# A change to a kernel

A Trainium2 kernel in raw Bass. Each change is traced through the code before it is run; then its result is given, and at the end why.

## The inputs

From the reference program:

~~~python
D_MODEL = 1024
BATCH = 1
SEQ = 256
DEPTH = 2
HEAD_DIM = 64
HEADS_PER_GROUP = 4
ATTN_GROUPS = ((128, 1), (512, 4), (2048, 16))
N_GROUPS = len(ATTN_GROUPS)
ATTN_HEADS = HEADS_PER_GROUP * N_GROUPS
QKV_W = ATTN_HEADS * HEAD_DIM
ATTN_OUT_W = HEADS_PER_GROUP * HEAD_DIM
CONV_W = D_MODEL
CONV_K = 31
D_FF = 2816
ROPE_THETA = 10000.0
EPS = 1e-6
N_BRANCH = 2
N_IN = 3 * QKV_W + 2 * CONV_W + N_BRANCH * D_MODEL
SPLITS = (QKV_W, 2 * QKV_W, 3 * QKV_W, 3 * QKV_W + 2 * CONV_W)
N_MOD = 9
NEG_INF = -1e30
kernel_name = "hybrid_dilated_attn_conformer_conv_macaron"
_drawn_inputs = setup_inputs
def setup_inputs(seed: int = 0) -> dict:
    key = jax.random.key(seed)
    ks = jax.random.split(key, 20)
    f32 = jnp.float32
    nrm = lambda k, shape, scale: (jax.random.normal(k, shape, f32) * scale)
    return {
        "x": nrm(ks[0], (BATCH, SEQ, D_MODEL), 1.0),
        "c": nrm(ks[1], (BATCH, D_MODEL), 1.0),
        "ada_w": nrm(ks[2], (DEPTH, D_MODEL, N_MOD * D_MODEL), 0.5 * D_MODEL ** -0.5),
        "ada_b": nrm(ks[3], (DEPTH, N_MOD * D_MODEL), 0.02),
        "norm_g": 1.0 + nrm(ks[4], (DEPTH, 3, D_MODEL), 0.02),
        "ffn_wg": nrm(ks[5], (DEPTH, 2, D_MODEL, D_FF), D_MODEL ** -0.5),
        "ffn_wu": nrm(ks[6], (DEPTH, 2, D_MODEL, D_FF), D_MODEL ** -0.5),
        "ffn_wd": nrm(ks[7], (DEPTH, 2, D_FF, D_MODEL), D_FF ** -0.5),
        "w_in": nrm(ks[8], (DEPTH, D_MODEL, N_IN), D_MODEL ** -0.5),
        "attn_wo": nrm(ks[9], (DEPTH, ATTN_OUT_W, D_MODEL), ATTN_OUT_W ** -0.5),
        "conv_w": nrm(ks[10], (DEPTH, CONV_K, CONV_W), CONV_K ** -0.5),
        "conv_b": nrm(ks[11], (DEPTH, CONV_W), 0.02),
        "conv_ln_g": 1.0 + nrm(ks[12], (DEPTH, CONV_W), 0.02),
        "conv_ln_b": nrm(ks[13], (DEPTH, CONV_W), 0.02),
        "conv_wo": nrm(ks[14], (DEPTH, CONV_W, D_MODEL), CONV_W ** -0.5),
        "w_out": nrm(ks[15], (DEPTH, D_MODEL, D_MODEL), D_MODEL ** -0.5),
        "final_g": 1.0 + nrm(ks[16], (D_MODEL,), 0.02),
    }
def setup_inputs(seed=0):
    import zlib
    import numpy as np
    out = dict(_drawn_inputs(seed))
    spreads = {}
    factors = {'ada_b': 2.75,
     'norm_g': 7.876,
     'conv_b': 29.986,
     'conv_ln_g': 57.306,
     'conv_ln_b': 51.159,
     'final_g': 8.21}
    for name, (base, spread) in spreads.items():
        noise = np.random.default_rng([zlib.crc32(name.encode()), seed]).standard_normal(out[name].shape)
        drawn = base * np.exp(spread * noise) if base else spread * noise
        out[name] = __import__('jax').numpy.asarray(drawn.astype(out[name].dtype))
    for name, factor in factors.items():
        out[name] = (out[name] * factor).astype(out[name].dtype)
    return out
~~~

## The kernel

This version passes the check below. Parts that the changes do not touch are left out, as marked.

~~~python
import itertools
from contextlib import ExitStack
import concourse.bass as bass
from concourse import mybir
ALU = mybir.AluOpType
ACT = mybir.ActivationFunctionType
AX = mybir.AxisListType
F32 = mybir.dt.float32
F32R = mybir.dt.float32r
BF16 = mybir.dt.bfloat16
P = 128
D = 1024
T = 256
DEPTH = 2
KC = D // P
TT = T // P
FF = 2816
NJ = FF // 256
HD = 64
HPG = 4
NG = 3
# ... lines 22 to 26 left out
GROUPS = 3 * DEPTH
NORMS = GROUPS + 1
PW = 2048
FFN_PANELS = 3 * NJ
M_U, M_QK, M_V0, M_V1, M_G, M_AO, M_G3, M_CO, M_WO = 0, 8, 14, 16, 17, 23, 24, 26, 30
MIX_PANELS = 34
LAYER_PANELS = 2 * FFN_PANELS + MIX_PANELS
PANELS = DEPTH * LAYER_PANELS
# ... lines 35 to 41 stand in the diff
    return p < FIRST_WHOLE or p % LAYER_PANELS - FFN_PANELS in WHOLE
SPLIT_PANELS = [p for p in range(PANELS) if not is_whole(p)]
def splits(p):
    return sum(q < p for q in SPLIT_PANELS)
def ffn_base(f):
    return (f // 2) * LAYER_PANELS + (f % 2) * (FFN_PANELS + MIX_PANELS)
def mix_base(l):
    return l * LAYER_PANELS + FFN_PANELS
# ... lines 50 to 67 stand in the diff
            n = ADA_AT[f + 1] - ADA_AT[f]
            return ADA_AT[f] + min(n, -(-n * i // 24))
    return ADA_AT[0]
C_ADAB, C_NG, C_CW = 0, 9 * KC, 12 * KC
C_CB = C_CW + TAPS * KC
C_LG, C_LB = C_CB + KC, C_CB + 2 * KC
C_LAYER = C_CB + 3 * KC
NPAR = DEPTH * C_LAYER
def decoder_program(nc, x_in, c_row, g_row, params, rope, ident, mask, ada_w, weights, out):
    with ExitStack() as ctx:
        base = (nc.sbuf_base + 31) // 32 * 32
        top = [base]
        def at(offset, name, shape, dt=F32):
            return nc.alloc_sbuf_tensor_at(name, shape, dt, offset=offset)
# ... lines 82 to 92 left out
        def sem(name):
            return ctx.enter_context(nc.semaphore(name))
        raw_at = room(RAW * PW * 4)
        raw = at(raw_at, "raw", [P, RAW, PW])
# ... lines 97 to 99 left out
        hF = sb("hF", [P, KC, T])
        hA_at = room(2 * KC * T * 4, 0)
        hA_hi = at(hA_at, "hA_hi", [P, KC, T], F32R)
        hA_lo = at(hA_at + KC * T * 4, "hA_lo", [P, KC, T], F32R)
        c_bc = sb("c_bc", [P, D])
        gate_bc = sb("gate_bc", [P, D])
        par = sb("par", [P, NPAR])
        mods = sb("mods", [P, GROUPS, 3 * KC])
        modb = sb("modb", [P, GROUPS, 2 * KC])
        gs = sb("gs", [P, GROUPS, KC])
        gcol = sb("gcol", [P, GROUPS, KC])
        mask_all = sb("mask_all", [P, TT * NG * T + P], BF16)
        mask_sb = mask_all[:, 0:TT * NG * T].rearrange("p (q g t) -> p q g t", q=TT, g=NG)
        rope_sb = sb("rope_sb", [P, 2, TT, HD])
        ident_sb = sb("ident_sb", [P, P])
# ... lines 115 to 117 left out
        ssq = sb("ssq", [P, TT])
        std = sb("std", [P, TT])
        rstd = sb("rstd", [P, TT])
# ... lines 121 to 142 left out
        xn_h = at(att_at + 8192, "xn_h", [P, TT, D])
# ... lines 144 to 151 left out
        mid_hi = at(gates_at + 4096, "mid_hi", [P, 2, T], F32R)
        mid_lo = at(gates_at + 6144, "mid_lo", [P, 2, T], F32R)
        end_hi = at(gates_at + 8192, "end_hi", [P, 2, P], F32R)
        end_lo = at(gates_at + 9216, "end_lo", [P, 2, P], F32R)
        product = at(gates_at + 8192, "product", [P, 2, D])
# ... lines 157 to 162 stand in the diff
        ps = ctx.enter_context(nc.psum_tensor("ps", [P, 8, 512], F32))
        S1 = ps[:, 0:2, :].rearrange("p b n -> p (b n)")[:, 0:NG * T].rearrange("p (g t) -> p g t", g=NG)
        S0 = ps[:, 2, 0:NG * P].rearrange("p (g t) -> p g t", g=NG)
        T1 = ps[:, 0:2, :].rearrange("p b n -> p (b n)")[:, 0:6 * P].rearrange("p (g k t) -> p g k t", g=NG, k=TT)
        T0 = S0
# ... lines 168 to 174 stand in the diff
        setup_done, c_ready = sem("setup_done"), sem("c_ready")
        hi_done, lo_done, panel_done = sem("hi_done"), sem("lo_done"), sem("panel_done")
        ada_step, bias_done, mods_done, gcol_done = sem("ada_step"), sem("bias_done"), sem("mods_done"), sem("gcol_done")
        xm_done, x_done, first_done = sem("xm_done"), sem("x_done"), sem("first_done")
        ssq_done, std_done, rstd_done, xn_done = sem("ssq_done"), sem("std_done"), sem("rstd_done"), sem("xn_done")
        hT_done, hf0_done, hf1_done = sem("hT_done"), sem("hf0_done"), sem("hf1_done")
        h_hi_done, h_lo_done = sem("h_hi_done"), sem("h_lo_done")
        half_done, silu_done, mid_done, turn_done = sem("half_done"), sem("silu_done"), sem("mid_done"), sem("turn_done")
        mid_hi_done, mid_lo_done = sem("mid_hi_done"), sem("mid_lo_done")
        sig_done, glu_done, uT_done, cin_done = sem("sig_done"), sem("glu_done"), sem("uT_done"), sem("cin_done")
        rope_mul, rope_done, qT_done, qk_done = sem("rope_mul"), sem("rope_done"), sem("qT_done"), sem("qk_done")
# ... lines 186 to 188 left out
        score_done, max_done, exp_done = sem("score_done"), sem("max_done"), sem("exp_done")
        rden_done, pT_done, probT_done = sem("rden_done"), sem("pT_done"), sem("probT_done")
        pv_done, o_done, oT_done = sem("pv_done"), sem("o_done"), sem("oT_done")
        o_hi_done, o_lo_done = sem("o_hi_done"), sem("o_lo_done")
        ao_done, ya_done = sem("ao_done"), sem("ya_done")
        bn_done, mv_done, ln_std, ln_rstd, ln_xn_done = (
            sem("bn_done"), sem("mv_done"), sem("ln_std"), sem("ln_rstd"), sem("ln_xn_done"))
        bT_done, ln_silu, ln_hi, ln_lo = sem("bT_done"), sem("ln_silu"), sem("ln_hi"), sem("ln_lo")
        co_done, yc_done, y_done, yT_done = sem("co_done"), sem("yc_done"), sem("y_done"), sem("yT_done")
        y_hi_done, y_lo_done = sem("y_hi_done"), sem("y_lo_done")
        final_done = sem("final_done")
# ... lines 200 to 210 stand in the diff
            return xn_q if n in (2, 5) else xn_h
        block = ctx.enter_context(nc.Block())
        @block.sync
        def _(sp):
            def load(p):
                if p >= RAW:
                    sp.wait_ge(panel_done, p - RAW + 1)
                sp.dma_start(raw[:, p % RAW, :], weights[p]).then_inc(raw_in[p % RAW], 16)
            sp.dma_start(c_bc[:], c_row.broadcast_to([P, D])).then_inc(c_in, 16)
            asked = 0
            def load_ada(last):
                nonlocal asked
                for q in range(asked, last):
                    if q >= ADA_RING:
# ... lines 225 to 244 stand in the diff
                    load_ada(min(ada_before(p - 4) + ADA_RING, ADA_AT[1] if p < mix_base(0) else len(ADA)))
            sp.wait_ge(ada_step, len(ADA))
            sp.dma_start(c_bc[:], g_row.broadcast_to([P, D])).then_inc(final_in, 16)
            for tt in range(TT):
                for half in range(2):
                    sp.wait_ge(final_done, 2 * tt + half + 1)
                    c = slice(half * 512, half * 512 + 512)
                    sp.dma_start(out[:, tt, c], xn_h[:, tt, c]).then_inc(out_done, 16)
            sp.wait_ge(out_done, 16 * 4)
# ... lines 254 to 257 left out
        def _(pe):
            hA, hB = (hA_hi, hA_lo), (hB_hi, hB_lo)
            def three(out_ap, stat, mov, start, stop):
                nc.tensor.matmul(out_ap, stat[0], mov[0], start=start, stop=False)
                nc.tensor.matmul(out_ap, stat[0], mov[1], start=False, stop=False)
                return nc.tensor.matmul(out_ap, stat[1], mov[0], start=False, stop=stop)
            def parts(p):
                return w_hi[:, splits(p) % HI, :], w_lo[:, p % RAW, :]
            def ready(p):
                if is_whole(p):
                    pe.wait_ge(raw_in[p % RAW], 16 * (p // RAW + 1))
                else:
                    pe.wait_ge(lo_done, splits(p) + 1)
            def k_half(p, h, tt, b, out_ap, last=None):
                t = slice(tt * P, (tt + 1) * P)
                for i in range(4):
                    k, c = 4 * b + i, slice(512 * i, 512 * i + 512)
                    if is_whole(p):
                        mm = nc.tensor.matmul(out_ap, hF[:, k, t], raw[:, p % RAW, c], start=(k == 0), stop=(k == KC - 1))
                    else:
                        hi, lo = parts(p)
                        mm = three(out_ap, (h[0][:, k, t], h[1][:, k, t]), (hi[:, c], lo[:, c]), k == 0, k == KC - 1)
                if tt == 1:
                    mm.then_inc(panel_done, 1)
                elif last is not None:
                    mm.then_inc(last, 1)
# ... lines 284 to 287 left out
            def two_chunks(p, mids, tt, halves, start, stop, last=None):
                hi, lo = parts(p)
                for half in halves:
                    for kk in range(2):
                        c = slice(kk * D + half * 512, kk * D + half * 512 + 512)
                        mm = three(acc(half, tt), (mids[0][:, kk, :], mids[1][:, kk, :]), (hi[:, c], lo[:, c]),
                                   start and kk == 0, stop and kk == 1)
                if tt == 1 and 1 in halves:
                    mm.then_inc(panel_done, 1)
                elif last is not None and 1 in halves:
# ... lines 298 to 304 stand in the diff
                                                 xn_of(n)[:, tt, k * P:(k + 1) * P], ident_sb[:])
                    mm.then_inc(hT_done, 1)
            def h_ready(n, tt, b):
                pe.wait_ge(h_lo_done, h_at(n, tt, b))
            def gu(j):
                return 4 + 2 * (j % 2)
            def turn(f, j, tts):
# ... lines 312 to 325 stand in the diff
                    for i, (pa, pb) in enumerate(pairs):
                        ready(pa)
                        if i == 0:
                            h_ready(n, tt, 0)
                        k_half(pa, hA, tt, 0, ps[:, banks[i] + tt, :])
                        if i == 1:
                            (between_last if tt else between_first)()
                        ready(pb)
# ... lines 334 to 359 stand in the diff
                j, (pa, pb) = NJ - 1, g[NJ - 1]
                ready(pa)
                k_half(pa, hA, 0, 0, ps[:, gu(j), :])
                turn(f, j - 1, (0, 1))
# ... lines 364 to 376 left out
            def mix(l):
# ... lines 378 to 555 left out
                def y_turn(h):
                    pe.wait_ge(y_done, 4 * l + 2 * h + 2)
                    for c in range(4):
                        for tt in range(TT):
                            k = 4 * h + c
                            mm = nc.tensor.transpose(ps[:, 4 + 2 * h + c // 2, (c % 2) * T + tt * P:(c % 2) * T + (tt + 1) * P],
# ... lines 562 to 579 left out
                w_out(1, 0, 0)
                w_out(1, 1, 0, first_done)
                w_out(0, 1, 1)
# ... lines 583 to 591 stand in the diff
                ffn(2 * l + 1)
        @block.scalar
        def _(act_e):
            def hi(p):
                if p >= PANELS or is_whole(p):
                    return
                s = splits(p)
                act_e.wait_ge(raw_in[p % RAW], 16 * (p // RAW + 1))
                if s >= HI:
                    act_e.wait_ge(panel_done, SPLIT_PANELS[s - HI] + 1)
                nc.scalar.copy(w_hi[:, s % HI, :], raw[:, p % RAW, :]).then_inc(hi_done, 1)
            preloads = itertools.count()
            def preload(func):
                i = next(preloads)
# ... lines 606 to 612 stand in the diff
                                     accum_out=ssq[:, tt:tt + 1]).then_inc(ssq_done, 1)
            def norm_std(n, tt):
                act_e.wait_ge(ssq_done, 2 * n + tt + 1)
# ... lines 616 to 629 stand in the diff
                act_e.wait_ge(gcol_done, g + 1)
                act_e.dma_start(gate_scratch[g], gcol[:, g, :]).then_inc(gate_stored, 16)
            def gate_load(g):
                act_e.wait_ge(gate_stored, 16 * (g + 1))
                if g > 0:
                    act_e.wait_ge(x_done, 4 * g)
# ... lines 636 to 660 stand in the diff
                hi(base + 3)
                norm_full(n, 1)
                norm_hi(n, 1, 0)
                norm_hi(n, 1, 1)
                preload(func)
                hi(base + 4)
# ... lines 667 to 696 stand in the diff
                    if j == 5:
                        gate_store(n)
# ... lines 699 to 716 left out
            def mix(l):
# ... lines 718 to 724 left out
                def conv_input(i):
# ... lines 726 to 728 left out
                    for c in (2 * i, 2 * i + 1):
                        o, b = C_LAYER * l + C_CW + c * TAPS, C_LAYER * l + C_CB + c
                        nc.scalar.activation(work[:, c, :], conv_in[:, c, 0:T], ACT.Identity, bias=par[:, b:b + 1],
                                             scale=par[:, o:o + 1]).then_inc(conv_first, 1)
                def qk_copy(g):
                    for w in range(2):
                        act_e.wait_ge(qT_done, 2 * (NG * l + g) + w + 1)
                        nc.scalar.activation(qkT[:, g, w, :, :], cols(4 + 2 * (g % 2) + w), ACT.Copy,
                                             scale=1.0 if w else HD ** -0.5).then_inc(qk_done, 1)
                def exps(h):
                    for q in range(TT):
                        u = 2 * h + q
                        act_e.wait_ge(max_done, 2 * HPG * l + u + 1)
                        nc.scalar.activation(probs[q][:], S1 if q else S0, ACT.Exp, bias=negmax[:, u:u + 1],
                                             accum_out=den[:, u:u + 1]).then_inc(exp_done, 1)
                def turned(h):
# ... lines 745 to 747 left out
                    nc.scalar.copy(probsT[:, :, 0, 0:P], T0).then_inc(probT_done, 1)
                    act_e.wait_ge(pT_done, 2 * (HPG * l + h) + 2)
                    nc.scalar.copy(probsT[:, :, :, P:T], T1).then_inc(probT_done, 1)
                def gate_copy(i):
                    act_e.wait_ge(panel_done, base + M_G + 2 * i + 2)
                    b = (6, 4)[i]
                    nc.scalar.copy(gates[:, :, 512 * i:512 * i + 512], ps[:, b:b + 2, :]).then_inc(raw_gate_done, 1)
                def o_high():
# ... lines 756 to 761 stand in the diff
                gated(1)
                hi(base + 6)
# ... lines 764 to 815 left out
                for i in range(4):
                    act_e.wait_ge(bT_done, 4 * l + i + 1)
                    for c in range(2):
                        k = 2 * i + c
                        nc.scalar.activation(work[:, k, :], cols(4 + i)[:, c, :], ACT.Silu,
                                             bias=par[:, C_LAYER * l + C_LB + k:C_LAYER * l + C_LB + k + 1],
                                             scale=par[:, C_LAYER * l + C_LG + k:C_LAYER * l + C_LG + k + 1]
# ... lines 823 to 846 left out
                norm_hi(n + 1, 0, 0)
                norm_hi(n + 1, 0, 1)
                hi(end + 2)
            act_e.wait_ge(c_in, 16)
# ... lines 851 to 859 stand in the diff
                ffn(2 * l + 1)
            norm_square(GROUPS, 1)
            norm_std(GROUPS, 1)
        @block.vector
        def _(dve):
            def minus(dst, whole, hi_part):
                return nc.vector.tensor_tensor(dst, whole, hi_part.bitcast(F32), ALU.subtract)
            def lo(p):
                if p >= PANELS or is_whole(p):
                    return
                s = splits(p)
                dve.wait_ge(hi_done, s + 1)
                minus(w_lo[:, p % RAW, :], raw[:, p % RAW, :], w_hi[:, s % HI, :]).then_inc(lo_done, 1)
            def ada(q):
# ... lines 874 to 878 left out
                nc.vector.scalar_tensor_tensor(out=product[:, q % 2, :], in0=ada_raw[:, q % ADA_RING, :], scalar=1.0, in1=c_bc[:],
                                               op0=ALU.mult, op1=ALU.mult,
# ... lines 881 to 887 stand in the diff
                both = modb[:, g, :].rearrange("p (w k) -> p w k", k=KC)
                dve.wait_ge(ada_step, q + 1)
                nc.vector.tensor_tensor(both[:, :, first:last], sums, bias, ALU.add).then_inc(bias_done, 1)
                bias_steps[0] += 1
                dve.wait_ge(bias_done, bias_steps[0])
                o = C_LAYER * (g // 3) + C_NG + (g % 3) * KC
                nc.vector.scalar_tensor_tensor(out=gs[:, g, first:last], in0=both[:, 1, first:last], scalar=1.0,
                                               in1=par[:, o + first:o + last], op0=ALU.add,
                                               op1=ALU.mult).then_inc(mods_done, 1)
# ... lines 897 to 901 left out
            def ada_units(first, last):
                for q in range(first, last):
                    ada(q)
                    g, w, k = ADA[q]
                    if k == KC - 1 and w == 1 and g > 0:
                        finish_norm(g, None, q)
                    elif k == KC - 1 and w == 2:
                        finish_gate(g, q)
            def x_update(b, tt):
# ... lines 911 to 921 left out
                for half in range(2):
                    c = slice(half * 512, half * 512 + 512)
                    dve.wait_ge(xm_done, 4 * b + 2 * tt + half + 1)
                    nc.vector.tensor_tensor(x[:, tt, c], xt[:, half, :], x[:, tt, c], ALU.add).then_inc(x_done, 1)
            def norm_recip(n, tt):
                dve.wait_ge(std_done, 2 * n + tt + 1)
                nc.vector.reciprocal(rstd[:, tt:tt + 1], std[:, tt:tt + 1]).then_inc(rstd_done, 1)
                dve.wait_ge(rstd_done, 2 * n + tt + 1)
            def norm_scale(n, tt):
                norm_recip(n, tt)
# ... lines 932 to 940 stand in the diff
                    op = nc.vector.tensor_scalar(hF[:, k, tt * P:(tt + 1) * P], ps[:, 2 + tt, i * P:(i + 1) * P],
                                                 gs[:, n, k:k + 1], modb[:, n, k:k + 1], ALU.mult, ALU.add)
                op.then_inc(hf1_done, 1)
            def norm_lo(n, tt, b):
                dve.wait_ge(h_hi_done, h_at(n, tt, b))
                t = slice(tt * P, (tt + 1) * P)
                minus(hA_lo[:, 4 * b:4 * b + 4, t], hF[:, 4 * b:4 * b + 4, t],
                      hA_hi[:, 4 * b:4 * b + 4, t]).then_inc(h_lo_done, 1)
            def hidden(f, j, tts):
                u = unit(f, j, tts[0])
# ... lines 951 to 964 stand in the diff
                    minus(lo_part, src, hi_part).then_inc(mid_lo_done, 1)
            def enter(n, base):
                norm_scale(n, 1)
                lo(base + 3)
# ... lines 969 to 972 left out
            def ffn(f):
                base, n, end = ffn_base(f), ffn_norm(f), ffn_base(f) + FFN_PANELS
                def ada_lo(p):
                    if f < 3:
                        ada_units(ada_before(p - 1), ada_before(p))
                    lo(p)
                if f > 0:
                    enter(n, base)
                    hidden(f, 0, (0, 1))
# ... lines 982 to 1000 stand in the diff
                j = NJ - 1
                lo(end - 1)
                mid_low(f, j - 1)
                hidden(f, j, (0,))
# ... lines 1005 to 1018 left out
            def mix(l):
# ... lines 1020 to 1170 left out
                norm_full(n + 1, 0)
                norm_lo(n + 1, 0, 0)
                norm_lo(n + 1, 0, 1)
                x_update(n, 1)
# ... lines 1175 to 1193 stand in the diff
                ffn(2 * l + 1)
            x_update(GROUPS - 1, 1)
            dve.wait_ge(final_in, 16)
            for tt in range(TT):
                norm_recip(GROUPS, tt)
                for half in range(2):
                    c = slice(half * 512, half * 512 + 512)
                    nc.vector.scalar_tensor_tensor(out=xn_h[:, tt, c], in0=x[:, tt, c], scalar=rstd[:, tt:tt + 1],
                                                   in1=c_bc[:, c], op0=ALU.mult, op1=ALU.mult).then_inc(final_done, 1)
def kernel(**inputs):
# ... lines 1204 to 1211 left out
    def rows(v):
        k = v.shape[0] // P
        return v.reshape(k, P, -1).transpose(1, 0, 2)
    def k_halves(w):
        r = rows(w)
        return r[:, 0:4].reshape(P, PW), r[:, 4:8].reshape(P, PW)
    panels = [None] * PANELS
# ... lines 1219 to 1230 stand in the diff
        for i in range(4):
            u = np.concatenate([w[:, u0 + 256 * i:u0 + 256 * i + 256], w[:, u0 + D + 256 * i:u0 + D + 256 * i + 256]], axis=1)
            panels[b + M_U + 2 * i], panels[b + M_U + 2 * i + 1] = k_halves(u)
# ... lines 1234 to 1238 left out
        for i in range(4):
            at = b + (M_G + 2 * i if i < 3 else M_G3)
# ... lines 1241 to 1253 left out
    parts = []
# ... lines 1255 to 1261 left out
    params = np.concatenate(parts, axis=1)
    half = HD // 2
# ... lines 1264 to 1266 left out
    rope = np.stack([np.concatenate([cos, cos], axis=1), np.concatenate([-sin, sin], axis=1)]).astype(np.float32)
    rope = rope.reshape(2, TT, P, HD).transpose(2, 0, 1, 3)
    mask = np.zeros((P, TT, NG, T), np.float32)
# ... lines 1270 to 1286 left out
~~~

## The check

Each version is built for the chip and then run in the instruction-level simulator with its race detector on. The run must end, and the outputs must be finite and agree with the reference within bounds. A version can fail by a data race, a semaphore race, a deadlock, NaN or inf, wrong values, a read of memory that it has not written, or a refusal by the build. The simulator fills memory that was never written with NaN and refuses most reads of bytes that still belong to an earlier tile.

## Change 1, to the kernel above

~~~diff
--- before.py
+++ after.py
@@ -35,7 +35,8 @@
 RAW = 6
 HI = 5
 WHOLE = (5, 7, 9, 11, 13, 15, 18, 20, 22, 25)
-FIRST_WHOLE = 4
+FIRST_WHOLE = 2
+FIRST_UNITS = 4
 QUOTA = (0, 0, 0, 0, 12, 11, 11, 11, 11, 11, 4, 11, 4, 11, 4, 16)
 HEAD_QUOTA = ((10, 10, 6), (11, 11, 7), (9, 9, 4), (12, 16, 4))
 def is_whole(p):
@@ -50,18 +51,22 @@
 def gate_panels(f, j):
     b = ffn_base(f)
     if j < 2:
-        return (b + j, b + 2 + j) if f == 0 else (b + 2 * j, b + 2 * j + 1)
+        return b + 2 * j, b + 2 * j + 1
     return b + 3 * j - 1, b + 3 * j
 def down_panel(f, j):
     b = ffn_base(f)
+    if f == 0 and j < 2:
+        return KC + j
     return b + 4 if j == 0 else b + 32 if j == NJ - 1 else b + 3 * j + 4
 ADA = [(0, w, k) for k in range(KC) for w in range(2)] + [(0, 2, k) for k in range(KC)]
 ADA += [(g, w, k) for g in range(1, GROUPS) for w in range(3) for k in range(KC)]
 ADA_AT = (16, 64, 104, 144)
 ADA_RING = 7
 def ada_before(p):
-    if p < 3:
+    if p < 3 + 6:
         return 16
+    if p < mix_base(0):
+        return ADA_AT[0] + min(48, -(-48 * (p - 8) // 23))
     for f in range(2 * DEPTH - 2, -1, -1):
         i = p - ffn_base(f) - 7
         if i >= 0 and f < 3:
@@ -157,6 +162,8 @@
         glu_at = room(4096)
         sg = at(glu_at, "sg", [P, TT, 256])
         glu = at(glu_at + 2048, "glu", [P, TT, 256])
+        mid2_hi = at(glu_at, "mid2_hi", [P, 2, T], F32R)
+        mid2_lo = at(glu_at + 2048, "mid2_lo", [P, 2, T], F32R)
         o_hi = at(att_at, "o_hi", [P, 2, T], F32R)
         o_lo = at(att_at + 2048, "o_lo", [P, 2, T], F32R)
         ctx.enter_context(nc.sbuf_tensor("slab", [P, top[0] - base], mybir.dt.uint8, align_bytes=32))
@@ -168,7 +175,10 @@
         def cols(bank):
             return ps[:, bank, :].rearrange("p (c t) -> p c t", t=T)
         gate_scratch = nc.dram_tensor("gate_scratch", (GROUPS, P, KC), F32).ap()
-        consts_in, tables_in, c_in, x_load = sem("consts_in"), sem("tables_in"), sem("c_in"), sem("x_load")
+        ident_in, norms_in, params_in = sem("ident_in"), sem("norms_in"), sem("params_in")
+        tables_in, c_in, x0_load, x1_load = sem("tables_in"), sem("c_in"), sem("x0_load"), sem("x1_load")
+        xn0_done, xn1_done, xT_done, hk_done, unit_done = (
+            sem("xn0_done"), sem("xn1_done"), sem("xT_done"), sem("hk_done"), sem("unit_done"))
         raw_in = [sem(f"raw_in{i}") for i in range(RAW)]
         ada_in = [sem(f"ada_in{i}") for i in range(ADA_RING)]
         gate_stored, gate_in, final_in, out_done = sem("gate_stored"), sem("gate_in"), sem("final_in"), sem("out_done")
@@ -200,11 +210,15 @@
         def ffn_norm(f):
             return 3 * (f // 2) + 2 * (f % 2)
         def h_at(n, tt, b):
-            return 4 * n + (2 * b + tt if n == 0 else 2 * tt + b) + 1
+            return KC + 4 * (n - 1) + 2 * tt + b + 1
         def unit(f, j, tt=0):
             return (NJ + 1) * f + j + tt + 1
-        def mods_at(g, b=1):
-            return b + 1 if g == 0 else g + 2
+        def mods_at(g):
+            return KC + g
+        def unit_bank(f, j):
+            return 2 * j if f == 0 and j < FIRST_UNITS else 4 + 2 * (j % 2)
+        def mid_parts(f, j):
+            return (mid2_hi, mid2_lo) if f == 0 and j in (1, 3) else (mid_hi, mid_lo)
         def acc(half, tt):
             return ps[:, 2 * half + tt, :]
         def xn_of(n):
@@ -225,20 +239,21 @@
                         sp.wait_ge(ada_step, q - ADA_RING + 1)
                     sp.dma_start(ada_raw[:, q % ADA_RING, :], ada_w[q]).then_inc(ada_in[q % ADA_RING], 16)
                 asked = max(asked, last)
-            load_ada(1)
-            sp.dma_start(x[:], x_in).then_inc(x_load, 16)
-            sp.dma_start(ident_sb[:], ident).then_inc(consts_in, 16)
-            sp.dma_start(par[:], params).then_inc(consts_in, 16)
-            load_ada(8)
+            sp.dma_start(x[:, 0, :], x_in[:, 0, :]).then_inc(x0_load, 16)
+            sp.dma_start(x[:, 1, :], x_in[:, 1, :]).then_inc(x1_load, 16)
+            sp.dma_start(ident_sb[:], ident).then_inc(ident_in, 16)
+            load_ada(2)
+            sp.dma_start(par[:, 0:C_CW], params[:, 0:C_CW]).then_inc(norms_in, 16)
             load(0)
-            load(1)
-            load_ada(16)
-            for p in range(2, 6):
+            for k in range(1, KC):
+                load_ada(2 * k + 2)
+                load(k)
+            for p in range(KC, PANELS):
                 load(p)
-            sp.dma_start(rope_sb[:], rope).then_inc(tables_in, 16)
-            sp.dma_start(mask_all[:], mask).then_inc(tables_in, 16)
-            for p in range(6, PANELS):
-                load(p)
+                if p == KC + 1:
+                    sp.dma_start(par[:, C_CW:NPAR], params[:, C_CW:NPAR]).then_inc(params_in, 16)
+                    sp.dma_start(rope_sb[:], rope).then_inc(tables_in, 16)
+                    sp.dma_start(mask_all[:], mask).then_inc(tables_in, 16)
                 if p == ffn_base(1) + 8:
                     sp.wait_ge(hT_done, 4 * 2 + 4)
                 if p < mix_base(0) or ffn_base(1) + 8 <= p < mix_base(1):
@@ -298,7 +313,7 @@
                     mm.then_inc(last, 1)
             def norm_turn(n, tt):
                 for b in range(2):
-                    pe.wait_ge(xn_done, 4 * n + 2 * tt + b + 1)
+                    pe.wait_ge(xn_done, 4 * (n - 1) + 2 * tt + b + 1)
                     for i in range(4):
                         k = 4 * b + i
                         mm = nc.tensor.transpose(ps[:, 2 * b + tt, i * P:(i + 1) * P],
@@ -312,14 +327,16 @@
                 pe.wait_ge(mid_done, unit(f, j, tts[-1] if len(tts) == 1 else 0))
                 for kk in range(2):
                     for tt in tts:
-                        bank, c = (gu(j), kk * T + tt * P) if len(tts) == 2 else (gu(j) + tt, kk * P)
+                        bank = unit_bank(f, j)
+                        bank, c = (bank, kk * T + tt * P) if len(tts) == 2 else (bank + tt, kk * P)
                         mm = nc.tensor.transpose(ps[:, bank, c:c + P], mid[:, tt, kk * P:(kk + 1) * P], ident_sb[:])
                 mm.then_inc(turn_done, 1)
             def down(f, j, tt, halves=(0, 1), last=None):
                 pe.wait_ge(mid_lo_done, unit(f, j, tt if j == NJ - 1 else 0))
                 ready(down_panel(f, j))
                 t = slice(tt * P, (tt + 1) * P)
-                mids = (end_hi, end_lo) if (j, tt) == (NJ - 1, 1) else (mid_hi[:, :, t], mid_lo[:, :, t])
+                mh, ml = mid_parts(f, j)
+                mids = (end_hi, end_lo) if (j, tt) == (NJ - 1, 1) else (mh[:, :, t], ml[:, :, t])
                 two_chunks(down_panel(f, j), mids, tt, halves, j == 0, j == NJ - 1, last)
             def two_groups(pairs, n, banks, between_first, between_last):
                 for tt in range(TT):
@@ -334,26 +351,70 @@
                         if i == 0:
                             h_ready(n, tt, 1)
                         k_half(pb, hA, tt, 1, ps[:, banks[i] + tt, :])
+            def first_turns():
+                for tt in range(TT):
+                    for k in range(KC):
+                        if k % 4 == 0:
+                            pe.wait_ge(xn1_done if tt else xn0_done, k // 4 + 1)
+                        mm = nc.tensor.transpose(ps[:, 4 + k // 2, (k % 2) * T + tt * P:(k % 2) * T + (tt + 1) * P],
+                                                 xn_h[:, tt, k * P:(k + 1) * P], ident_sb[:])
+                        if tt == 1 and k % 2:
+                            mm.then_inc(hT_done, 1)
+            def k_step(k, u, tt):
+                t, c = slice(tt * P, (tt + 1) * P), slice(512 * u, 512 * u + 512)
+                out_ap = ps[:, unit_bank(0, u) + tt, :]
+                if is_whole(k):
+                    return nc.tensor.matmul(out_ap, hF[:, k, t], raw[:, k % RAW, c], start=(k == 0), stop=False)
+                hi, lo = parts(k)
+                return three(out_ap, (hA_hi[:, k, t], hA_lo[:, k, t]), (hi[:, c], lo[:, c]), k == 0, k == KC - 1)
+            def first_units():
+                for k in range(KC - 2):
+                    ready(k)
+                    if is_whole(k):
+                        pe.wait_ge(hk_done, k + 1)
+                    else:
+                        pe.wait_ge(h_lo_done, k + 1)
+                    for u in range(FIRST_UNITS):
+                        if k == 0 and u == 2:
+                            pe.wait_ge(xT_done, 4)
+                        for tt in range(TT):
+                            mm = k_step(k, u, tt)
+                    mm.then_inc(panel_done, 1)
+                for u in range(FIRST_UNITS):
+                    for tt in range(TT):
+                        for k in range(KC - 2, KC):
+                            if u == 0 and tt == 0:
+                                ready(k)
+                                pe.wait_ge(h_lo_done, k + 1)
+                            mm = k_step(k, u, tt)
+                            if u == FIRST_UNITS - 1 and tt == 1:
+                                mm.then_inc(panel_done, 1)
+                    if u < FIRST_UNITS - 1:
+                        mm.then_inc(unit_done, 1)
+                    if u in (1, 2):
+                        turn(0, u - 1, (0, 1))
+                pe.wait_ge(mid_lo_done, unit(0, 1))
             def ffn(f):
                 n = ffn_norm(f)
                 g = [gate_panels(f, j) for j in range(NJ)]
                 if f == 0:
-                    for b in range(2):
-                        for j in range(2):
-                            ready(g[j][b])
-                            for tt in range(TT):
-                                pe.wait_ge(hf1_done if b else hf0_done, tt + 1)
-                                k_half(g[j][b], hA, tt, b, ps[:, gu(j) + tt, :])
-                    turn(f, 0, (0, 1))
+                    first_units()
+                    down(f, 0, 0)
+                    down(f, 0, 1)
+                    turn(f, 2, (0, 1))
+                    down(f, 1, 0)
+                    down(f, 1, 1)
+                    turn(f, 3, (0, 1))
+                    down(f, 2, 0)
+                    down(f, 2, 1)
                 else:
                     two_groups(g[:2], n, (gu(0), gu(1)), lambda: norm_turn(n, 1), lambda: turn(f, 0, (0, 1)))
-                down(f, 0, 0)
-                down(f, 0, 1)
-                for j in range(2, NJ - 1):
-                    if (f, j) == (0, 2):
-                        h_ready(0, 1, 1)
+                    down(f, 0, 0)
+                    down(f, 0, 1)
+                for j in range(2 if f else FIRST_UNITS, NJ - 1):
                     both(g[j][0], hA, 0, gu(j))
-                    turn(f, j - 1, (0, 1))
+                    if f or j > FIRST_UNITS:
+                        turn(f, j - 1, (0, 1))
                     both(g[j][1], hA, 1, gu(j))
                     down(f, j - 1, 0)
                     down(f, j - 1, 1)
@@ -583,9 +644,8 @@
                 w_out(1, 0, 1)
                 norm_turn(n + 1, 0)
                 w_out(1, 1, 1)
-            pe.wait_ge(consts_in, 32)
-            norm_turn(0, 0)
-            norm_turn(0, 1)
+            pe.wait_ge(ident_in, 16)
+            first_turns()
             for l in range(DEPTH):
                 ffn(2 * l)
                 mix(l)
@@ -606,7 +666,7 @@
                 nc.scalar.activation(spare[:, i:i + 1], eps[:], func)
             def norm_square(n, tt):
                 if n == 0:
-                    act_e.wait_ge(x_load, 16)
+                    act_e.wait_ge(x1_load, 16)
                 else:
                     act_e.wait_ge(x_done, 4 * (n - 1) + 2 * tt + 2)
                 nc.scalar.activation(xn_of(n)[:, tt, :], x[:, tt, :], ACT.Square,
@@ -616,14 +676,14 @@
                 nc.scalar.activation(std[:, tt:tt + 1], ssq[:, tt:tt + 1], ACT.Sqrt, bias=eps[:, 0:1],
                                      scale=1.0 / D).then_inc(std_done, 1)
             def norm_full(n, tt):
-                act_e.wait_ge(mods_done, mods_at(n, 0))
+                act_e.wait_ge(mods_done, mods_at(n))
                 act_e.wait_ge(hT_done, 4 * n + 2 * tt + 1)
                 for k in range(4):
                     op = nc.scalar.activation(hF[:, k, tt * P:(tt + 1) * P], ps[:, tt, k * P:(k + 1) * P], ACT.Identity,
                                               bias=modb[:, n, k:k + 1], scale=gs[:, n, k:k + 1])
                 op.then_inc(hf0_done, 1)
             def norm_hi(n, tt, b):
-                act_e.wait_ge(hf1_done if b else hf0_done, 2 * n + tt + 1)
+                act_e.wait_ge(hf1_done if b else hf0_done, 2 * (n - 1) + tt + 1)
                 t = slice(tt * P, (tt + 1) * P)
                 nc.scalar.copy(hA_hi[:, 4 * b:4 * b + 4, t], hF[:, 4 * b:4 * b + 4, t]).then_inc(h_hi_done, 1)
             def gate_store(g):
@@ -636,25 +696,48 @@
                 row = gate_scratch[g:g + 1].rearrange("o p k -> o (p k)")
                 act_e.dma_start(gate_bc[:], row.broadcast_to([P, D])).then_inc(gate_in, 16)
             def silu(f, j, tts):
-                pb = gate_panels(f, j)[1]
                 if tts == (0,):
                     act_e.wait_ge(half_done, f + 1)
+                elif f == 0 and j < FIRST_UNITS - 1:
+                    act_e.wait_ge(unit_done, j + 1)
+                elif f == 0 and j == FIRST_UNITS - 1:
+                    act_e.wait_ge(panel_done, KC)
                 else:
-                    act_e.wait_ge(panel_done, pb + 1)
+                    act_e.wait_ge(panel_done, gate_panels(f, j)[1] + 1)
                 u = unit(f, j, tts[0])
                 if u > 1:
                     act_e.wait_ge(mid_done, u - 1)
-                bank = 4 + 2 * (j % 2)
+                bank = unit_bank(f, j)
                 nc.scalar.activation(act[:, tts[0]:tts[-1] + 1, :], ps[:, bank + tts[0]:bank + tts[-1] + 1, 0:256],
                                      ACT.Silu).then_inc(silu_done, 1)
             def mid_high(f, j, tt=None):
-                bank = 4 + 2 * (j % 2)
+                bank = unit_bank(f, j)
                 act_e.wait_ge(turn_done, unit(f, j, tt or 0))
                 if tt is None:
-                    nc.scalar.copy(mid_hi[:], cols(bank)).then_inc(mid_hi_done, 1)
+                    nc.scalar.copy(mid_parts(f, j)[0][:], cols(bank)).then_inc(mid_hi_done, 1)
                 else:
                     src = ps[:, bank + tt, 0:2 * P].rearrange("p (k t) -> p k t", t=P)
                     nc.scalar.copy(end_hi[:] if tt else mid_hi[:, :, 0:P], src).then_inc(mid_hi_done, 1)
+            def first_norm():
+                for i in range(4):
+                    act_e.wait_ge(hT_done, i + 1)
+                    nc.scalar.copy(hF[:, 2 * i:2 * i + 2, :], cols(4 + i)).then_inc(xT_done, 1)
+                    if i == 0:
+                        first_full(0)
+                preload(ACT.Silu)
+                first_hi(0)
+                for k in range(1, KC):
+                    first_full(k)
+                    first_hi(k)
+                    hi(k)
+            def first_full(k):
+                act_e.wait_ge(xT_done, k // 2 + 1)
+                act_e.wait_ge(mods_done, k + 1)
+                nc.scalar.activation(hF[:, k, :], hF[:, k, :], ACT.Identity, bias=modb[:, 0, k:k + 1],
+                                     scale=gs[:, 0, k:k + 1]).then_inc(hk_done, 1)
+            def first_hi(k):
+                act_e.wait_ge(hk_done, k + 1)
+                nc.scalar.copy(hA_hi[:, k, :], hF[:, k, :]).then_inc(h_hi_done, 1)
             def enter(n, base, func):
                 norm_square(n, 1)
                 norm_std(n, 1)
@@ -667,30 +750,36 @@
             def ffn(f):
                 base, n, end = ffn_base(f), ffn_norm(f), ffn_base(f) + FFN_PANELS
                 if f == 0:
-                    for tt in range(TT):
-                        norm_full(0, tt)
-                    preload(ACT.Silu)
-                    hi(4)
-                    for b in range(2):
-                        for tt in range(TT):
-                            norm_hi(0, tt, b)
+                    first_norm()
+                    hi(8)
+                    silu(f, 0, (0, 1))
+                    silu(f, 1, (0, 1))
+                    mid_high(f, 0)
+                    hi(9)
+                    silu(f, 2, (0, 1))
+                    mid_high(f, 1)
+                    hi(10)
+                    silu(f, 3, (0, 1))
+                    hi(11)
+                    hi(12)
+                    mid_high(f, 2)
+                    hi(13)
+                    mid_high(f, 3)
+                    hi(14)
                 else:
                     enter(n, base, ACT.Silu)
-                silu(f, 0, (0, 1))
-                hi(base + 5)
-                if f == 0:
-                    silu(f, 1, (0, 1))
-                    mid_high(f, 0)
-                else:
+                    silu(f, 0, (0, 1))
+                    hi(base + 5)
                     mid_high(f, 0)
                     silu(f, 1, (0, 1))
-                hi(base + 6)
-                hi(base + 7)
-                hi(base + 8)
-                for j in range(2, NJ - 1):
+                    hi(base + 6)
+                    hi(base + 7)
+                    hi(base + 8)
+                for j in range(2 if f else FIRST_UNITS, NJ - 1):
                     pa = gate_panels(f, j)[0]
                     hi(pa + 4)
-                    mid_high(f, j - 1)
+                    if f or j > FIRST_UNITS:
+                        mid_high(f, j - 1)
                     hi(pa + 5)
                     silu(f, j, (0, 1))
                     hi(pa + 6)
@@ -756,6 +845,8 @@
                     act_e.wait_ge(oT_done, l + 1)
                     nc.scalar.copy(o_hi[:], cols(3)).then_inc(o_hi_done, 1)
                 enter(n, base, ACT.Sigmoid)
+                if l == 0:
+                    act_e.wait_ge(params_in, 16)
                 gated(0)
                 hi(base + 5)
                 conv_input(0)
@@ -851,9 +942,13 @@
             nc.scalar.activation(c_bc[:], c_bc[:], ACT.Silu).then_inc(c_ready, 1)
             act_e.wait_ge(setup_done, 2)
             preload(ACT.Sqrt)
-            for tt in range(TT):
-                norm_square(0, tt)
-                norm_std(0, tt)
+            norm_std(0, 0)
+            norm_square(0, 1)
+            norm_std(0, 1)
+            act_e.wait_ge(rstd_done, 2)
+            for half in range(2):
+                c = slice(half * 512, half * 512 + 512)
+                nc.scalar.activation(xn_h[:, 1, c], x[:, 1, c], ACT.Copy, scale=rstd[:, 1:2]).then_inc(xn1_done, 1)
             for l in range(DEPTH):
                 ffn(2 * l)
                 mix(l)
@@ -881,7 +976,7 @@
                                                accum_out=mods[:, g, n:n + 1]).then_inc(ada_step, 1)
             bias_steps = [0]
             def finish_norm(g, b, q):
-                first, last = (0, KC) if b is None else (4 * b, 4 * b + 4)
+                first, last = (0, KC) if b is None else (b, b + 1)
                 o = C_LAYER * (g // 3) + C_ADAB + (g % 3) * 3 * KC
                 bias = par[:, o:o + 2 * KC].rearrange("p (w k) -> p w k", k=KC)[:, :, first:last]
                 sums = mods[:, g, 0:2 * KC].rearrange("p (w k) -> p w k", k=KC)[:, :, first:last]
@@ -932,9 +1027,9 @@
                 for half in range(2):
                     c = slice(half * 512, half * 512 + 512)
                     nc.vector.tensor_scalar(xn_of(n)[:, tt, c], x[:, tt, c], rstd[:, tt:tt + 1], None,
-                                            ALU.mult).then_inc(xn_done, 1)
+                                            ALU.mult).then_inc(xn_done if n else xn0_done, 1)
             def norm_full(n, tt):
-                dve.wait_ge(mods_done, mods_at(n, 1))
+                dve.wait_ge(mods_done, mods_at(n))
                 dve.wait_ge(hT_done, 4 * n + 2 * tt + 2)
                 for i in range(4):
                     k = 4 + i
@@ -951,14 +1046,15 @@
                 dve.wait_ge(silu_done, u)
                 if u > 1:
                     dve.wait_ge(turn_done, unit(f, j - 1) if j else u - 1)
-                bank, c = 4 + 2 * (j % 2), slice(tts[0], tts[-1] + 1)
+                bank, c = unit_bank(f, j), slice(tts[0], tts[-1] + 1)
                 nc.vector.tensor_tensor(mid[:, c, :], act[:, c, :], ps[:, bank + tts[0]:bank + tts[-1] + 1, 256:512],
                                         ALU.mult).then_inc(mid_done, 1)
             def mid_low(f, j, tt=None):
-                bank = 4 + 2 * (j % 2)
+                bank = unit_bank(f, j)
                 dve.wait_ge(mid_hi_done, unit(f, j, tt or 0))
                 if tt is None:
-                    minus(mid_lo[:], cols(bank), mid_hi[:]).then_inc(mid_lo_done, 1)
+                    hi_part, lo_part = mid_parts(f, j)
+                    minus(lo_part[:], cols(bank), hi_part[:]).then_inc(mid_lo_done, 1)
                 else:
                     src = ps[:, bank + tt, 0:2 * P].rearrange("p (k t) -> p k t", t=P)
                     hi_part, lo_part = (end_hi[:], end_lo[:]) if tt else (mid_hi[:, :, 0:P], mid_lo[:, :, 0:P])
@@ -982,19 +1078,28 @@
                     lo(base + 5)
                     mid_low(f, 0)
                     hidden(f, 1, (0, 1))
+                    lo(base + 6)
+                    lo(base + 7)
                 else:
-                    lo(3)
-                    lo(4)
+                    lo(8)
                     hidden(f, 0, (0, 1))
-                    lo(5)
                     hidden(f, 1, (0, 1))
                     mid_low(f, 0)
-                lo(base + 6)
-                lo(base + 7)
-                for j in range(2, NJ - 1):
+                    lo(9)
+                    hidden(f, 2, (0, 1))
+                    mid_low(f, 1)
+                    hidden(f, 3, (0, 1))
+                    ada_lo(10)
+                    ada_lo(11)
+                    ada_lo(12)
+                    mid_low(f, 2)
+                    ada_lo(13)
+                    mid_low(f, 3)
+                for j in range(2 if f else FIRST_UNITS, NJ - 1):
                     pa = gate_panels(f, j)[0]
                     ada_lo(pa + 3)
-                    mid_low(f, j - 1)
+                    if f or j > FIRST_UNITS:
+                        mid_low(f, j - 1)
                     ada_lo(pa + 4)
                     hidden(f, j, (0, 1))
                     ada_lo(pa + 5)
@@ -1175,19 +1280,26 @@
                 lo(end + 2)
             nc.vector.memset(eps[:], EPS).then_inc(setup_done, 1)
             dve.wait_ge(c_ready, 1)
-            ada_units(0, 3)
-            for tt in range(TT):
-                norm_scale(0, tt)
-            ada_units(3, 8)
-            dve.wait_ge(consts_in, 32)
-            finish_norm(0, 0, 7)
-            ada_units(8, 16)
-            finish_norm(0, 1, 15)
-            norm_full(0, 0)
-            norm_full(0, 1)
-            for b in range(2):
-                for tt in range(TT):
-                    norm_lo(0, tt, b)
+            def first_lo(k):
+                dve.wait_ge(h_hi_done, k + 1)
+                minus(hA_lo[:, k, :], hF[:, k, :], hA_hi[:, k, :]).then_inc(h_lo_done, 1)
+            dve.wait_ge(x0_load, 16)
+            nc.vector.scalar_tensor_tensor(out=xn_h[:, 0, :], in0=x[:, 0, :], scalar=1.0, in1=x[:, 0, :], op0=ALU.mult,
+                                           op1=ALU.mult, accum_out=ssq[:, 0:1]).then_inc(ssq_done, 1)
+            norm_scale(0, 0)
+            dve.wait_ge(c_ready, 1)
+            ada_units(0, 1)
+            norm_recip(0, 1)
+            ada_units(1, 2)
+            dve.wait_ge(norms_in, 16)
+            finish_norm(0, 0, 1)
+            for k in range(1, KC):
+                ada_units(2 * k, 2 * k + 2)
+                finish_norm(0, k, 2 * k + 1)
+                first_lo(k - 1)
+                lo(k)
+            first_lo(KC - 1)
+            dve.wait_ge(params_in, 16)
             for l in range(DEPTH):
                 ffn(2 * l)
                 mix(l)
@@ -1219,12 +1331,19 @@
     for l in range(DEPTH):
         for s in range(2):
             f = 2 * l + s
+            first = []
             for j in range(NJ):
                 c = slice(256 * j, 256 * j + 256)
                 gu = np.concatenate([a["ffn_wg"][l, s][:, c], a["ffn_wu"][l, s][:, c]], axis=1)
                 pa, pb = gate_panels(f, j)
-                panels[pa], panels[pb] = k_halves(gu)
+                if f == 0 and j < FIRST_UNITS:
+                    first.append(rows(gu))
+                else:
+                    panels[pa], panels[pb] = k_halves(gu)
                 panels[down_panel(f, j)] = rows(a["ffn_wd"][l, s][c]).reshape(P, PW)
+            if f == 0:
+                for k in range(KC):
+                    panels[k] = np.concatenate([r[:, k] for r in first], axis=1)
         w, b = a["w_in"][l], mix_base(l)
         qkv = NG * 256
         u0, g0 = 3 * qkv, 3 * qkv + 2 * D
~~~

### Trace

1. The diff, in order.
 - Constants: `FIRST_WHOLE` 4 to 2, new `FIRST_UNITS = 4`.
 - `gate_panels`, `down_panel`, `ada_before`: panel numbering and adaLN unit schedule for ffn 0.
 - `mid2_hi`, `mid2_lo` placed over `sg`/`glu`.
 - Semaphores: `ident_in`, `norms_in`, `params_in`, `x0_load`, `x1_load`, `xn0_done`, `xn1_done`, `xT_done`, `hk_done`, `unit_done`.
 - Helpers `h_at`, `mods_at`, `unit_bank`, `mid_parts`.
 - SP: new load order.
 - PE: `norm_turn` count, `turn`, `down`, `first_turns`, `k_step`, `first_units`, a new ffn 0 head.
 - ACT: `norm_full`, `norm_hi`, `silu`, `mid_high`, `first_norm`, ffn head, params wait, prologue.
 - DVE: `finish_norm` per k, `norm_scale`, `hidden`, `mid_low`, ffn head, prologue.
 - Host: panels 0..7 hold one k row block of four units.

2. Panels. Do all 33 slots get data once? Downs take 8, 9, 10, 13, 16, ..., 31, 32; gates from j=4 take 11,12, 14,15, ..., 29,30; `first` fills 0..7. Each `r[:, k]` is 512 wide and four give 2048 = `PW`, matching `c = slice(512 * u, ...)`. PE consumes 0..7, 8, 9, 10, 11, 12, 13, 14 in order. `panel_done` rises once for each of k=0..5 and twice at u=3, tt=1 for k=6,7, reaching 8. Consistent.

3. PSUM. Units 0..3 fill banks 0..7. The initial transposes sit in banks 4..7. Can unit 2 overwrite bank 4 before ACT has copied it? `pe.wait_ge(xT_done, 4)` at k=0, u=2 stands before that write. `down(0,0)` opens banks 0 and 2, where turned mid 0 and mid 1 lie; `pe.wait_ge(mid_lo_done, unit(0, 1))` is a wait for 2, and `mid_low` follows `mid_hi_done`, so both readers have finished. Banks 1 and 3 were last read by `hidden`, before `mid_done` 1 and 2. Unit 4 writes banks 4 and 5 after `down(0,2)` waited for `mid_lo_done` 3. Unit 5's banks 6 and 7 follow the wait for 4 in `down(0,3)`. Closed.

4. mid buffers. `mid_high(0,2)` rewrites `mid_hi` after `turn_done` 3, and `turn(0,2)` follows `down(0,0)` on PE. The Trainium skill (TensorE page) states that matmuls complete in program order, so the reads are over. `mid_high(0,3)` rewrites `mid2_hi` after turn 4, which follows `down(0,1)`. Each mid2 part is 2·256·4 = 2048 bytes, both inside the 4096-byte room. `mid` itself is rewritten by `hidden(0,1)` after `turn_done` 1. These hold.

5. Norm counts. `hT_done` gains four in the prologue, so n=1 starts at 5. `h_at(1,0,0)` = 9 after eight `first_lo`; `mods_at(1)` = 9 after eight per-k `finish_norm(0, ...)`; `hf0_done` and `xn_done` are rebased with n-1. `first_full` waits for its copy and for `mods_done`, and `first_hi` waits for `hk_done`. `norm_recip(0,1)` supplies `rstd_done` 2 for ACT's tt=1 scaling. No mismatch.

6. adaLN schedule. Does DVE execute every unit 0..143? The prologue runs `ada_units(2 * k, 2 * k + 2)` up to k=7, hence units 0..15. In ffn 0 the order is `lo(8)`, later plain `lo(9)`, then `ada_lo(10)`. `ada_lo(p)` runs `ada_units(ada_before(p - 1), ada_before(p))`.
 - `ada_before(8)` = 16, from `p < 3 + 6`.
 - `ada_before(9)` = 16 + min(48, -(-48·1//23)) = 16 + 3 = 19.
 - `ada_before(10)` = 16 + 5 = 21.
 So `ada_lo(10)` starts at 19. The interval 16..18 belongs to p=9, and p=9 got only `lo(9)`. In the earlier version the formula still gave 16 at p=7 and the first `ada_lo` was 8, so nothing was skipped there. The printed DVE head has no other call covering 16, 17, 18.

7. Consequence. `ada_step` increments once per executed unit, so after unit q≥19 it reads q+1-3. After `ada_lo(11)`, unit 22 is done and `ada_step` is 20. `ada_lo(12)` covers 23 and 24; unit 23 is (0,2,7) and calls `finish_gate(0, 23)`, whose body is left out. Can it be bypassed? Unit 39 is (1,1,7) and calls `finish_norm(1, None, 39)`, which prints `dve.wait_ge(ada_step, q + 1)`, a wait for 40. Only 37 increments exist, and the only incrementer is DVE's own `ada`, later in the same queue. DVE stops there at the latest. SP's final `sp.wait_ge(ada_step, len(ADA))` would want 144 while 141 are available.

8. Does SP stall earlier? For p=13 it asks up to 19+7 = 26; units 23..25 wait for `ada_step` 17, 18, 19, available after units 19..21. At p=14 the limit is 28; unit 27 waits for 21, which unit 23 supplies. SP may later trail by three, but cannot repair the count.

9. Is ring memory also disturbed? Unit 16 and unit 23 both load slot 2. The release for 23 comes from unit 19, and nobody waits for unit 16's completion. The Trainium skill (DMA page) says two DMAs on one queue are not ordered in their writes. Whether that leaves a write-write race, and how the detector treats one queue, is not shown; unit 16's load is normally long finished.

10. Weighing. The banks, mid buffers and normal semaphores line up. Units 16..18 are never computed, gate sums 0..2 of group 0 stay unwritten, and the shortfall of three leaves DVE waiting for its own future increments on every schedule. The slot 2 overwrite is the lesser possibility. The forecast is a hang during ffn 0.

Verdict before the run: it deadlocks (chance of passing: 3 in 100).

### Result

The version deadlocked.

~~~text
DeadlockException: Deadlock detected!
simulate(): machine quiescent with 6 timeline(s) still parked — deadlock:
  Core 0: DVE waits for an instruction of its own.
  Core 0: DVE is stuck at I-8009 (TensorScalarPtr, kernel.py:974): ada_step (Sem134) is 16 and must be >= 18. DVE I-8009 (TensorScalarPtr, kernel.py:974) would add 1, but DVE is stuck at it; 124 more instructions would add to it.
  Core 0: SP is stuck at I-182 (DMACopy, kernel.py:240): ada_step (Sem134) is 16 and must be >= 17. DVE I-8009 (TensorScalarPtr, kernel.py:974) would add 1, but DVE is stuck at it; 124 more instructions would add to it.
  Core 0: PE is stuck at I-1088 (EventSemaphore, just before kernel.py:276): mid_lo_done (Sem155) is 2 and must be >= 3. DVE I-8034 (TensorTensor, kernel.py:961) would add 1, but comes 15 instructions after I-8009, where DVE is stuck; 45 more instructions would add to it.
  Core 0: PL is stuck at I-10435 (EventSemaphore, just after kernel.py:271): barrier_Pool_Activation_PE_DVE_SP_gather (Sem96) is 0 and must be >= 4. ACT I-10426 (Drain, just after kernel.py:676) would add 1, but comes 758 instructions after I-6696, where ACT is stuck; 3 more instructions would add to it.
  Core 0: ACT is stuck at I-6696 (EventSemaphore, just before kernel.py:662): raw_in2 (Sem114) is 32 and must be >= 48. SP I-188 (DMACopy, kernel.py:232) would add 16, but comes 3 instructions after I-182, where SP is stuck; 30 more instructions would add to it.
~~~

## Trying a fix

Step 6 found it: units 16..18 are never run. The message has `ada_step` at 16 with DVE needing 18, likely unit 19's wait on unit 17; 124 later increments plus the stuck one give step 7's 141. The repair runs these units at panel 9.

~~~diff
--- before.py
+++ after.py
@@ -1086,5 +1086,5 @@
                     hidden(f, 1, (0, 1))
                     mid_low(f, 0)
-                    lo(9)
+                    ada_lo(9)
                     hidden(f, 2, (0, 1))
                     mid_low(f, 1)
~~~

`ada_lo(9)` runs units 16 to 18 before `lo(9)`, so the units are contiguous up to 63 in ffn 0 and 144 in all. SP has asked for units up to 22 by panel 8, so their data needs no later panel. Later requests trail by at most seven units, matching `ADA_RING`. The remaining risk is a race or count in the tail of ffn 0 or the mixer, which the stop hid; the rebased counts printed for n = 1 agree. Chance of passing: 85 in 100.

The patched version passed the check.

The run confirms that the schedule now completes and the outputs agree with the reference; the patched version was not run on a chip. The patch cures the fault: units 16 to 18 are now issued, with no wait loosened and nothing of the change given up. Another place to mend would be `ada_before`, made to stay at 16 up to p=9. That "likely unit 19's wait" is meant rests on left-out lines of `ada`. The sum above leaves out the 16 increments already made: 16, the stuck one and 124 more give 141. Also, SP's requests do not trail: they run ahead of the executed units, by at most seven.

## Why change 1 failed

The rule comes from the code: `ada_lo(p)` covers only the units between `ada_before(p - 1)` and `ada_before(p)`, so the first such call must start where the prologue ended, and the calls must join without a gap. Before the change the formula still gave 16 at p=7 and the loop began with `ada_lo(8)`, so the plain `lo` calls skipped an empty interval.

A chip would hang too (not run): the waits are in the program, VectorE's queue is strict FIFO, and the Trainium skill (debugging hangs) lists unsatisfiable semaphore waits as a cause.

The trace in hindsight. The forecast was right. Step 6 decided it.

Step 7 is false in "After `ada_lo(11)`, unit 22 is done and `ada_step` is 20": DVE stops earlier and the count stays 16. Its bound at unit 39 was only a latest point; the earlier guard is likely in left-out lines of `ada`.

Step 8 is false in "available after units 19..21": the release of 17 never comes, and SP stops at unit 23's load. Its "which unit 23 supplies" is false for the same reason: unit 23 never runs, and SP never gets to p=14. So is step 9's "The release for 23 comes from unit 19", because unit 19 never completes.

Step 9's doubt over slot 2 is not reached, since that load is never issued; the patched version executes unit 16 before releasing the slot.

The deadlock left the later steps of the kernel untested in the failing version; the patched version ran them with the same bank and mid-buffer lines.

To carry over. When a schedule function is consumed in intervals (`f(p - 1)` to `f(p)`) and some calls become plain ones, evaluate it at both ends of each remaining call, and check that the first starts where the prologue stopped and that each later one starts where the one before it ended.
